# A change to a kernel

A Trainium2 kernel in raw Bass. Each change is traced through the code before it is run; then its result is given, and at the end why.

## The inputs

From the reference program:

~~~python
D_MODEL = 2048
BATCH = 1
SEQ = 256
DEPTH = 1
H_A = 8
DQK_A = 128
DV_A = 256
D_A = H_A * DV_A
QK_A = H_A * DQK_A
CHUNK = 64
CONV_K = 4
H_B = 16
D_NOPE = 128
D_ROPE = 64
D_HQK = D_NOPE + D_ROPE
D_VB = 128
D_B = H_B * D_VB
Q_LORA = 512
KV_LORA = 512
Q_BLOCK = 128
ROPE_THETA = 10000.0
EPS = 1e-6
NEG_INF = -1e30
SPLIT_SIZES = (QK_A, QK_A, D_A, D_A, H_A, H_A, D_A, Q_LORA, KV_LORA, D_ROPE, D_B, D_MODEL, D_MODEL)
N_IN = sum(SPLIT_SIZES)
MIX_WIDTH = D_MODEL
FOURIER_WIDTH = MIX_WIDTH // 2
N_FOURIER_GROUPS = 4
FOURIER_GROUP_DIM = FOURIER_WIDTH // N_FOURIER_GROUPS
ATTN_WIDTH = MIX_WIDTH - FOURIER_WIDTH
HEAD_DIM = 128
N_HEADS = ATTN_WIDTH // HEAD_DIM
WINDOW_DILATIONS = ((128, 1), (512, 4), (2048, 16))
D_FF = 4 * D_MODEL
IN_WIDTH = FOURIER_WIDTH + 3 * ATTN_WIDTH
RMS_EPS = 1e-6
_drawn_inputs = setup_inputs
def setup_inputs(seed=0):
    out = dict(first_inputs(seed))
    for name, value in second_inputs(seed + 1).items():
        if name != "x":
            out[name + "_2"] = value
    return out
def setup_inputs(seed=0):
    import zlib
    import numpy as np
    out = dict(_drawn_inputs(seed))
    spreads = {}
    factors = {'norm_g': 6.729,
     'mlstm_norm_g': 31.607,
     'q_lat_g': 8.0,
     'kv_lat_g': 8.0,
     'q_norm_g': 8.0,
     'k_norm_g': 8.0,
     'norm_mix_g_2': 19.491,
     'norm_mlp_g_2': 19.856,
     'norm_final_g_2': 7.493}
    for name, (base, spread) in spreads.items():
        noise = np.random.default_rng([zlib.crc32(name.encode()), seed]).standard_normal(out[name].shape)
        drawn = base * np.exp(spread * noise) if base else spread * noise
        out[name] = __import__('jax').numpy.asarray(drawn.astype(out[name].dtype))
    for name, factor in factors.items():
        out[name] = (out[name] * factor).astype(out[name].dtype)
    return out
~~~

## The kernel

This version passes the check below. Parts that the changes do not touch are left out, as marked.

~~~python
import concourse.bass as bass
from concourse import mybir
from contextlib import ExitStack, contextmanager
import numpy as np
P = 128
TOK, TT = 256, 2
D = 2048
KT = D // P
CW = 512
H_A, DK_A, DV_A = 8, 128, 256
H_B, D_NOPE, D_ROPE, D_HQK = 16, 128, 64, 192
H_2, HD_2 = 8, 128
# ... lines 13 to 19 left out
RING = 4
NORM_FULL = 8
NORM_LORA = 2
NORM_UP = 4
UP_W = 256
# ... lines 25 to 35 left out
ORDER_IN = [(0, 2, 1, 3, 5, 4, 6, 7) if at[0] == 2 else (0, 2, 3, 1, 5, 4, 6, 7) for at in SUM_AT_IN]
# ... lines 37 to 55 left out
def place_of(piece):
    if piece < DEEP:
        return piece % RING
    if piece >= PIECES - RING:
        return piece % RING + RING_DEEP
    n = (piece - DEEP) % RING_DEEP
    return RING + n if n < 2 else (DEEP + n - 2) % RING
CONSTS = {}
PARAMS = {}
def _columns(table, names):
    at = 0
# ... lines 67 to 70 left out
N_CONSTS = _columns(CONSTS, [("ident", 128), ("attn_mask", 384), ("ml_mask", 256)])
EARLY = {}
N_EARLY = _columns(EARLY, [("tri", 128), ("ones", 128), ("inv_freq", 32)])
# ... lines 74 to 76 left out
LATENT = ("r0", "v0", "r1", "v1", "k0", "v2", "k1", "v3", "k2", "q0", "k3", "q1", "q2", "q3")
# ... lines 78 to 84 left out
    for g, at in enumerate(((8, 0), (9, 0), (13, 0), (13, 1), (14, 0), (14, 1), (14, 3), (14, 4))):
# ... lines 86 to 92 left out
    def add(self, k=1):
        self.n += k
    def at(self, ahead=0):
        v = self.n + ahead
        return v if self.reg is None else self.reg * self.step + v
# ... lines 98 to 110 left out
def build(nc, stream, x_in, consts_in, early_in, params_in, pos_in, dft_in, alibi_in, fg_in, wf_in, z_store, ga_store, gb_store,
# ... lines 112 to 114 left out
    MUL, ADD, SUB, MAX, MIN = ALU.mult, ALU.add, ALU.subtract, ALU.max, ALU.min
    ctx = ExitStack()
    with ctx:
        base = 16512
        K = 1024
        def place(name, shape, dt, kb):
            return nc.alloc_sbuf_tensor_at(name, shape, dt, offset=base + int(kb * K))
# ... lines 122 to 124 left out
        a_both = place("a_both", [P, KT, 2, TOK], f32r, 64)
        a_hi, a_lo = a_both[:, :, 0, :], a_both[:, :, 1, :]
# ... lines 127 to 182 left out
        hi_places = [w_hi[:, i, :] for i in range(RING)] + [w_hi_deep[:, i, :] for i in range(2)]
        hi_places += [w_hi_end[:, i, :] for i in range(RING)]
        lo_places = [w_lo[:, i, :] for i in range(RING)] + [w_lo_deep[:, i, :] for i in range(2)]
        lo_places += [w_lo_end[:, i, :] for i in range(RING)]
        e_at = 180.25
        early = place("early", [P, N_EARLY], f32, e_at)
        mrow = place("mrow", [8, 2, P + TOK], f32, e_at + 2)
# ... lines 190 to 193 left out
        at = 192.25
        cst = place("cst", [P, N_CONSTS], f32, at)
# ... lines 196 to 198 left out
        at = -(-at * K // 32) * 32 / K
# ... lines 200 to 205 left out
        def little(name, shape, dt=f32):
            nonlocal at
            n = 1
            for s in shape[1:]:
                n *= s
            t = place(name, shape, dt, at)
# ... lines 212 to 222 stand in the diff
        pos_f = little("pos_f", [P, TT])
        ss1 = little("ss1", [P, TT])
        ms1 = little("ms1", [P, TT])
        inv1 = little("inv1", [P, TT])
        ss_l = little("ss_l", [P, 2, TT])
        ms_l = little("ms_l", [P, 2, TT])
        inv_l = little("inv_l", [P, 2, TT])
        ml_ss = little("ml_ss", [P, TT])
        ml_r = little("ml_r", [P, TT])
        ml_t = little("ml_t", [P, TT])
        ml_ms = little("ml_ms", [P, TT])
        ml_f = little("ml_f", [P, TT])
        ss_kr = little("ss_kr", [P, TT])
        ss_q = little("ss_q", [P, TT, H_B])
        ss_qr = little("ss_qr", [P, TT, H_B])
        inv_q = little("inv_q", [P, TT, H_B])
        ss_k = little("ss_k", [P, TT, 4])
        inv_k = little("inv_k", [P, TT, 4])
        nmax = little("nmax", [P, 2, TT])
        nb = little("nb", [P, 2, TT])
        den = little("den", [P, 2, TT])
        rden = little("rden", [P, TT])
        ss2 = little("ss2", [P, TT, 4])
        inv2 = little("inv2", [P, TT])
        inv3 = little("inv3", [P, TT])
# ... lines 248 to 254 stand in the diff
        proj_all = psum("proj", (P, 4, 512))
        proj = [proj_all[:, i, :] for i in range(4)]
        tbank = [psum(f"tbank{i}") for i in range(2)]
        bank_a = psum("bank_a")
        bank_b = psum("bank_b")
        parts = (tbank + [bank_a, bank_b], proj)
        parts_in = ([bank_a, bank_b] + tbank, proj)
        x_banks = tbank + [proj[2], proj[3], bank_a, bank_b] + tbank
        ident = cst[:, CONSTS["ident"]]
# ... lines 264 to 274 left out
        w_rest = sem("w_rest")
        w_used = sem("w_used")
# ... lines 277 to 285 left out
        early_ready = sem("early_ready")
        par_ready = sem("par_ready")
        pos_ready = sem("pos_ready")
        dve_seq = sem("dve_seq")
# ... lines 290 to 292 left out
        pool_init = sem("pool_init")
# ... lines 294 to 303 left out
        m_row = sem("m_row")
# ... lines 305 to 325 left out
        k_rot_clear = sem("k_rot_clear")
# ... lines 327 to 373 left out
        def _(sp):
            ident_cols = CONSTS["ident"]
            sp.dma_start(cst[:, ident_cols], consts_in[:, ident_cols]).then_inc(ident_ready, 16)
            for c in range(4):
                if c == 2:
                    sp.dma_start(raw[:, 0, :], stream[0]).then_inc(raw_landed[0], 16)
                cols = slice(c * CW, (c + 1) * CW)
                sp.dma_start(nat[:, :, cols], x_v[:, :, cols]).then_inc(x_ready[c], 16)
            sp.dma_start(raw[:, 1, :], stream[1]).then_inc(raw_landed[1], 16)
            sp.dma_start(early[:, :], early_in).then_inc(early_ready, 16)
            for u in range(2, RING):
                sp.dma_start(raw[:, u, :], stream[u]).then_inc(raw_landed[u], 16)
            sp.dma_start(cst[:, ident_cols.stop:], consts_in[:, ident_cols.stop:]).then_inc(cst_ready, 16)
            for u in range(RING, UNITS):
                sp.wait_ge(w_rest, FIRST_PIECE[u - RING] + 2)
# ... lines 389 to 391 left out
            for n, c in ((3, 3), (4, 0)):
                cols = slice(c * CW, (c + 1) * CW)
                sp.wait_ge(out_ready, n)
                sp.dma_start(out_v[:, 1, cols], nat[:, 1, cols]).then_inc(stored, 16)
            sp.wait_ge(stored, 16 * 4)
        @block.gpsimd
        def _(pool):
            pool.dma_start(par[:, :], params_in).then_inc(par_ready, 16)
            pool.dma_start(pos_i[:, :], pos_in).then_inc(pos_ready, 16)
# ... lines 401 to 407 stand in the diff
                asked.add()
                pool.wait_ge(pow_asked, asked.at())
                nc.gpsimd.tensor_tensor(dst, src, neg_half[:, 0:width], ALU.pow).then_inc(pow_done, 1)
            flat = lambda ap: ap.rearrange("p a b -> p (a b)")
            power(inv1[:, :], ms1[:, :], TT)
            pool.wait_ge(z_full, 1)
# ... lines 414 to 416 left out
                power(ml_f[:, :], ml_ms[:, :], TT)
            pool.wait_ge(z_full, 2)
            pool.dma_start(ga_store, z2[:, :, :]).then_inc(z_out, 16)
            for h in range(4, H_A):
                power(ml_f[:, :], ml_ms[:, :], TT)
                pool.wait_ge(z_full, 3 + h - 4)
                c = slice((h - 4) * CW, (h - 3) * CW)
                pool.dma_start(gb_store[:, :, c], z1[:, :, c]).then_inc(z_out, 16)
            pool.wait_ge(ml_done, H_A)
            nc.gpsimd.memset(k_rot[1][0:64, :], 0.0).then_inc(k_rot_clear, 1)
            pool.wait_ge(k_rot_clear, 1)
            for name in LATENT:
                h = slice(4 * int(name[1]), 4 * int(name[1]) + 4)
                if name[0] == "k":
                    power(flat(inv_k[:, :, :]), flat(ss_k[:, :, :]), TT * 4)
                if name[0] == "q":
                    asked.add()
                    pool.wait_ge(pow_asked, asked.at())
                    nc.gpsimd.tensor_tensor(inv_q[:, :, h], ss_q[:, :, h],
                                            neg_half[:, 0:TT * 4].rearrange("p (t h) -> p t h", t=TT),
                                            ALU.pow).then_inc(pow_done, 1)
            pool.wait_ge(w_used, RING + FIRST_PIECE[1 + 4 * 30 + 14])
            for c in range(4):
                cols = slice(c * CW, (c + 1) * CW)
                pool.dma_start(yb[:, :, cols], z_store[:, :, cols]).then_inc(yb_in[c], 16)
# ... lines 442 to 444 left out
            pool.wait_ge(w_used, RING + FIRST_PIECE[1 + 4 * 30 + 14 + 4 * 8] + 1)
# ... lines 446 to 452 left out
            pool.wait_ge(w_rest, FIRST_PIECE[SUM_UNITS[-1]] + 4)
# ... lines 454 to 457 left out
        def _(pe):
# ... lines 459 to 485 left out
            def project(hi, lo, k0=0, pieces=NORM_FULL, slot=None, before=None, free=None):
                banks = [proj[2 * (chunk.n % 2) + t] for t in range(TT)]
# ... lines 488 to 491 left out
                for j in range(pieces):
                    if before:
                        before(j)
                    pe.wait_ge(w_rest, piece.at(1))
                    s = place_of(piece.n) if piece.reg is None else piece.n % RING
                    for k in range(2):
                        kt = k0 + 2 * j + k
# ... lines 499 to 505 left out
                    last.then_inc(w_used, 1)
# ... lines 507 to 510 left out
            def turn(buf, ready):
# ... lines 512 to 523 left out
                def before(j):
                    pe.wait_ge(t_by_dve, first[0] + j + 1)
                return tail, head, before
            pe.sem_inc(w_used, RING)
# ... lines 528 to 539 left out
            for j in range(2):
                pe.wait_ge(t_by_dve, 4 * j + 4)
                pe.wait_ge(w_rest, piece.at(1))
                s = piece.n % RING
                for k in range(8):
                    kt = 8 * j + k
                    wh, wl = w_hi[:, s, k * P:(k + 1) * P], w_lo[:, s, k * P:(k + 1) * P]
                    o = proj[0][:, 0:TOK]
                    nc.tensor.matmul(o, wh, a_hi[:, kt, :], start=(kt == 0), stop=False)
                    nc.tensor.matmul(o, wh, a_lo[:, kt, :], start=False, stop=False)
                    last = nc.tensor.matmul(o, wl, a_hi[:, kt, :], start=False, stop=(kt == KT - 1))
                last.then_inc(w_used, 1)
                piece.add()
            chunk.add()
            def gates_slot(j):
                tri, ones = early[:, EARLY["tri"]], early[:, EARLY["ones"]]
                if j == 0:
                    pe.wait_ge(proj_read, 2)
                    for t in range(TT):
                        last = nc.tensor.transpose(bank_b[:, t * P:(t + 1) * P], stg2[:, 0, t * P:(t + 1) * P], ident)
                    last.then_inc(small_t, 1)
                if j == 2:
                    pe.wait_ge(lf_ready, 1)
                    pe.wait_ge(early_ready, 16)
                    nc.tensor.matmul(bank_a[:, 0:8], tri, lf[:, 0, :], start=True, stop=True)
                    nc.tensor.matmul(bank_a[:, 8:16], ones, lf[:, 0, :], start=True, stop=False)
                    nc.tensor.matmul(bank_a[:, 8:16], tri, lf[:, 1, :], start=False, stop=True).then_inc(f_sum, 1)
                if j == 3:
                    pe.wait_ge(a_ready, 1)
                    for t in range(TT):
                        last = nc.tensor.transpose(bank_b[0:8, t * P:(t + 1) * P], a_nat[:, t, :], ident)
                    last.then_inc(a_row, 1)
# ... lines 572 to 578 stand in the diff
                if j == 1:
                    pe.wait_ge(staged, n)
                if j in at:
                    group(from_nat(stg, at.index(j)), by)
            project(a_hi, a_lo, slot=gates_slot)
            for i in range(1, 4):
                project(a_hi, a_lo, slot=lambda j: stg_slot(j, i, at=(1, 3)))
# ... lines 586 to 589 left out
            def weights(ahead, half):
                s = place_of(piece.n + ahead)
                cols = slice(half * CW, (half + 1) * CW)
                return hi_places[s][:, cols], lo_places[s][:, cols]
            def plain_step(kt, whole, hi, lo, first=False):
                for h in range(2):
                    pe.wait_ge(w_rest, piece.at(1))
                    for t in range(TT):
                        tok = slice(t * P, (t + 1) * P)
                        for n in range(2):
                            last = product(whole[2 * t + n], hi[:, kt + h, tok], lo[:, kt + h, tok],
                                           *weights(0, n), first=first and h == 0)
                    last.then_inc(w_used, 1)
                    piece.add()
            def sum_step(kt, whole, mixed, hi, lo, s_hi, s_lo, rest, first, end):
                t0, t1 = slice(0, P), slice(P, TOK)
                a, b = kt, kt + 1
                pe.wait_ge(w_rest, piece.at(1))
                product(mixed[0], hi[:, a, t0], lo[:, a, t0], *weights(0, 0), first=first, end=end)
                product(whole[0], hi[:, b, t0], lo[:, b, t0], *weights(0, 1)).then_inc(w_used, 1)
                piece.add()
                pe.wait_ge(ms_rest, rest)
                pe.wait_ge(w_rest, piece.at(1))
                product(whole[1], s_hi[:, 3, :], s_lo[:, 3, :], *weights(0, 0)).then_inc(w_used, 1)
                piece.add()
                pe.wait_ge(w_rest, piece.at(1))
                product(mixed[1], s_hi[:, 1, :], s_lo[:, 1, :], *weights(0, 0), first=first, end=end)
                product(mixed[3], s_hi[:, 0, :], s_lo[:, 0, :], *weights(0, 1), first=first, end=end).then_inc(w_used, 1)
                piece.add()
                pe.wait_ge(w_rest, piece.at(1))
                product(mixed[2], s_hi[:, 2, :], s_lo[:, 2, :], *weights(0, 0), first=first, end=end)
                product(whole[2], hi[:, b, t1], lo[:, b, t1], *weights(0, 1)).then_inc(w_used, 1)
                piece.add()
            def end_step(kt, whole, hi, lo):
                pe.wait_ge(w_rest, piece.at(2))
# ... lines 625 to 630 left out
                last.then_inc(w_used, 2)
                piece.add(2)
            def pair_in(p):
# ... lines 634 to 640 left out
                for step in range(STEPS):
                    kt = 2 * ORDER_IN[p][step]
# ... lines 643 to 647 left out
                    if step in at:
                        i = at.index(step)
                        sum_step(kt, whole, mixed, a_hi, a_lo, xs_hi[:, i], xs_lo[:, i], i + 1, i == 0, i == len(at) - 1)
                    elif step == STEPS - 1:
                        end_step(kt, whole, a_hi, a_lo)
                    else:
                        plain_step(kt, whole, a_hi, a_lo, first=step == 0)
                chunk.add(2)
            project(a_hi, a_lo, slot=lambda j: stg_slot(j, 4, at=(1, 3)))
            project(a_hi, a_lo)
            for p in range(PAIRS_IN):
                pair_in(p)
            project(a_hi, a_lo, free=(part_read, 5 * (PAIRS_IN - 1) + 1))
            pe.wait_ge(part_read, 5 * PAIRS_IN)
            project(a_hi, a_lo, slot=lambda j: stg_slot(j, 5))
            def mlstm_slot(h):
                def slot(j):
                    if h == 0:
                        stg_slot(j, 6)
                    if j == 1:
                        if h == 0:
                            pe.wait_ge(qk_ready, 8)
                            pe.wait_ge(m_row, 1)
                        wait(pe, ml_done, h)
# ... lines 672 to 678 stand in the diff
                        if h == 0:
                            pe.wait_ge(v_ready, 8)
                            pe.wait_ge(pool_init, 3)
                        pt = stg2[:, 1, 0:384]
                        nc.tensor.matmul(bank_b[:, 0:DV_A + 1], pt[:, 0:P], v_a[:, 0, h, :], start=True, stop=True)
                        nc.tensor.matmul(bank_a[:, 0:DV_A + 1], pt[:, P:2 * P], v_a[:, 0, h, :], start=True, stop=False)
                        nc.tensor.matmul(bank_a[:, 0:DV_A + 1], pt[:, 2 * P:3 * P], v_a[:, 1, h, :], start=False,
                                         stop=True).then_inc(ml_o, 1)
                return slot
            for h in range(H_A):
                project(a_hi, a_lo, slot=mlstm_slot(h))
# ... lines 690 to 704 left out
                    else:
                        if part == 0:
                            a_first.append(by_dve.n)
                        (group_aside if part in ASIDE else lambda src: group(src, by_dve))(from_nat(nat, part))
            pe.wait_ge(ml_done, H_A)
            def scores_b(h):
                wait(pe, s_read, h)
                if h == 0:
                    pe.wait_ge(k_rot_clear, 1)
                pe.wait_ge(k_rot_ready, h + 1)
                tiles = ((0, P, 0), (1, TOK, P))
                for t, keys, to in tiles:
                    nc.tensor.matmul(bank_a[:, to:to + keys], qn_t[:, h, t * P:(t + 1) * P], kn_t[:, h, 0:keys],
                                     start=(t == 0), stop=False)
                for t, keys, to in tiles:
                    last = nc.tensor.matmul(bank_a[:, to:to + keys], qr_t[:, h // 2, t * P:(t + 1) * P],
                                            k_rot[h % 2][:, 0:keys], start=False, stop=(t == TT - 1))
# ... lines 722 to 726 left out
            def values_b(h, n):
# ... lines 728 to 733 left out
                nc.tensor.matmul(bank_b[:, 0:P], pt[:, 0:P], v0, start=True, stop=True)
                nc.tensor.matmul(bank_b[:, P:2 * P], pt[:, P:2 * P], v0, start=True, stop=False)
                nc.tensor.matmul(bank_b[:, P:2 * P], pt[:, 2 * P:3 * P], v1, start=False, stop=True).then_inc(o_done, 1)
# ... lines 737 to 870 left out
                    channels_dft(FG - 1)
                if j == 1:
                    fourier_map(FG - 1)
            m_tail, m_head, m_before = turn(nat, lambda g: pe.wait_ge(res_ready, 8 + 2 * (g // 2 + 1)))
            projection(mix_slot, mix_before, m_tail)
            up = Tally()
# ... lines 877 to 897 stand in the diff
            def project_last():
                wait(pe, proj_read, chunk.at(-1) * 2)
                begin = piece.n
                for t in range(TT):
                    for j in range(NORM_FULL):
                        s = place_of(begin + j)
                        if t == 0:
                            pe.wait_ge(w_rest, piece.at(1))
                            piece.add()
                        for k in range(2):
                            kt, cols = 2 * j + k, slice(k * CW, (k + 1) * CW)
                            mh, ml = m_hi[:, kt, t * P:(t + 1) * P], m_lo[:, kt, t * P:(t + 1) * P]
                            b = proj[2 * (chunk.n % 2) + t]
                            wh, wl = hi_places[s][:, cols], lo_places[s][:, cols]
                            nc.tensor.matmul(b, mh, wh, start=(kt == 0), stop=False)
                            nc.tensor.matmul(b, mh, wl, start=False, stop=False)
                            last = nc.tensor.matmul(b, ml, wh, start=False, stop=(kt == KT - 1))
# ... lines 915 to 940 left out
            for n in range(N_SLABS):
                for c in range(UP_CHUNKS):
# ... lines 943 to 947 left out
                    project_up(slot=(lambda j: (m_head(2), m_head(3)) if j == 1 else None) if first else None,
                               before=(lambda j: m_before(2 * j + 1)) if first else None)
# ... lines 950 to 959 left out
        def _(act):
            piece, done, chunk, tr, seq = Tally(), Tally(), Tally(), Tally(), Tally()
            sums = Tally()
            A = nc.scalar.activation
            def chain(ins):
                ins.then_inc(act_seq, 1)
                seq.add()
                act.wait_ge(act_seq, seq.at())
            def split(n=1):
                for _ in range(n):
# ... lines 970 to 980 left out
                    if not (deep and piece.n >= PIECES - RING):
                        act.wait_ge(w_used, piece.at(RING + 1 - RING_DEEP if deep else 1))
                    s = place_of(piece.n) if piece.reg is None else piece.n % RING
                    A(hi_places[s][:, 0:width], src, ACT.Copy).then_inc(w_rounded, 1)
# ... lines 985 to 992 left out
            def banks():
                act.wait_ge(w_used, done.at(RING))
# ... lines 995 to 1025 left out
            A(stg2[:, 0, 0:TOK], banks()[0][:, 0:TOK], ACT.Copy).then_inc(proj_read, 2)
            def exp_slot(j):
# ... lines 1028 to 1031 left out
                if j == 7:
                    act.wait_ge(m_sum, 1)
                    A(expm[:, :, :], expm[:, :, :], ACT.Exp, scale=-1.0).then_inc(m_exp, 1)
# ... lines 1035 to 1058 left out
            tiles = Tally()
# ... lines 1060 to 1069 left out
            def take_o(p, n):
                act.wait_ge(whole_added, 4 * (p + 1))
                for t in range(TT):
                    if n == 0:
                        act.wait_ge(gated, tiles.at(2))
# ... lines 1075 to 1079 left out
            def take_z(p, n):
                act.wait_ge(whole_added, 4 * (p + 1))
                for t in range(TT):
                    act.wait_ge(gated, tiles.at(2))
# ... lines 1084 to 1088 left out
            def pair_in(p):
                for step in range(STEPS):
                    def slot(j):
# ... lines 1092 to 1097 left out
                        if step == SUM_AT_IN[p][-1] + 1 and j == 0:
                            act.wait_ge(w_used, done.at(RING))
                            if p >= 5:
                                act.wait_ge(gated, tiles.at(2))
# ... lines 1102 to 1111 left out
            for i in range(2):
                def lat_slot(j, i=i):
                    if i == 0 and j < 2:
                        take(PAIRS_IN - 1, j)
                    if i == 0 and j == 4:
                        act.wait_ge(gated, tiles.at(2))
# ... lines 1118 to 1123 left out
            for h in range(H_A):
                def slot(j, h=h):
                    if h == 0 and 1 <= j <= 2:
                        high(lat_hi, 2 + 2 * j, "kv_lat_g", 2 * (j - 1))
                    if j == 1:
                        act.wait_ge(ml_e, 2 * h + 2)
                        A(stg2[:, 0, 0:384], stg2[:, 0, 0:384], ACT.Exp, scale=-1.0).then_inc(ml_w, 1)
# ... lines 1131 to 1178 left out
            def place_key(h):
                if h < H_B:
                    act.wait_ge(t_by_act, copied.at())
                    r = slice(64 * (h % 2), 64 * (h % 2) + 64)
                    A(k_rot[h % 2][r, :], kr_t[r, h // 2, :], ACT.Copy).then_inc(k_rot_ready, 1)
# ... lines 1184 to 1199 left out
            def squares(c):
# ... lines 1201 to 1203 left out
                before = sum(other[0] != "v" for other in LATENT[:c])
                wait(act, squared, before - 1)
# ... lines 1206 to 1208 left out
            for c, name in enumerate(LATENT):
# ... lines 1210 to 1220 left out
                if name[0] == "v":
# ... lines 1222 to 1224 left out
                    A(v_b[:, 1, m * CW:(m + 1) * CW], banks()[1][:, :], ACT.Copy, scale=inv_ckv[:, 1:2]).then_inc(proj_read, 1)
# ... lines 1226 to 1286 left out
            def heads_2(n):
# ... lines 1288 to 1292 left out
                if odd and h + 1 < H_2:
# ... lines 1294 to 1296 left out
                    for t in range(TT):
                        last = A(s[:, t * TOK:(t + 1) * TOK], s[:, t * TOK:(t + 1) * TOK], ACT.Exp,
                                 bias=nmax[:, h % 2, t:t + 1], accum_out=den[:, h % 2, t:t + 1])
                    last.then_inc(p_ready, 1)
            for i in range(2):
                def slot(j, i=i):
# ... lines 1303 to 1309 stand in the diff
                for t, b in enumerate(banks()):
                    A(v2[:, t, i * CW:(i + 1) * CW], b[:, :], ACT.Copy, scale=inv2[:, t:t + 1]).then_inc(proj_read, 1)
            for c in range(2):
                def slot(j, c=c):
                    heads_2(8 * c + j)
                    if c and 5 <= j < 7:
                        high(a_hi, 2 * (j - 5))
# ... lines 1317 to 1320 left out
                for t, b in enumerate(banks()):
                    A(uf[:, t, c * CW:(c + 1) * CW], b[:, :], ACT.Copy, scale=inv2[:, t:t + 1]).then_inc(proj_read, 1)
            split()
            high(a_hi, 4)
# ... lines 1325 to 1328 left out
            def mapped(g):
                act.wait_ge(f_y, g + 1)
                A(a_hi[:, 8 + 2 * g:10 + 2 * g, :], bank_b[:, :].rearrange("p (a b) -> p a b", a=2),
# ... lines 1332 to 1364 left out
            def pair(q):
                for step in range(STEPS):
                    def slot(j):
                        if q % 2 == 0 and step == 0 and j == 0:
                            round_hidden(UP_CHUNKS - 1)
                        if step == SUM_AT[-1] + 1 and j == 0:
                            act.wait_ge(w_used, done.at(RING))
# ... lines 1372 to 1380 left out
            for n in range(N_SLABS):
                for c in range(UP_CHUNKS):
# ... lines 1383 to 1396 left out
                    act.wait_ge(w_used, done.at(RING))
# ... lines 1398 to 1418 left out
            cols = slice(CW, 3 * CW)
            A(nat[:, 1, cols], nat[:, 1, cols], ACT.Copy, scale=inv4[:, 1:2]).then_inc(out_ready_act, 1)
            act.wait_ge(out_ready_act, 1)
            act.dma_start(out_v[:, 1, cols], nat[:, 1, cols]).then_inc(stored, 16)
        @block.vector
        def _(dve):
            piece, done, chunk, tr, seq, his = (Tally() for _ in range(6))
            V = nc.vector
            def chain(ins):
                ins.then_inc(dve_seq, 1)
                seq.add()
                dve.wait_ge(dve_seq, seq.at())
            def split(n=1):
                for _ in range(n):
# ... lines 1433 to 1440 left out
                    V.tensor_tensor(lo_places[s][:, 0:width], src, hi_places[s][:, 0:width].bitcast(f32),
                                    SUB).then_inc(w_rest, 1)
# ... lines 1443 to 1445 left out
            def sum_weights(u):
# ... lines 1447 to 1450 left out
                if i > 1:
                    dve.wait_ge(w_rest, FIRST_PIECE[SUM_UNITS[i - 2]] + 4)
# ... lines 1453 to 1463 left out
            def banks():
                dve.wait_ge(w_used, done.at(RING))
# ... lines 1466 to 1518 left out
            def rope_k():
# ... lines 1520 to 1528 left out
                chain(V.tensor_tensor(d1, d1, d2, SUB))
# ... lines 1530 to 1532 left out
            def gates_slot(j):
                if j == 0:
                    dve.wait_ge(pow_done, 1)
                    dve.wait_ge(small_t, 1)
                    for t in range(TT):
                        last = V.tensor_scalar(sm[:, t, :], bank_b[:, t * P:t * P + 80], inv1[:, t:t + 1], None, MUL)
                    chain(last)
                    bias = par[:, PARAMS["gate_b"]].unsqueeze(1).to_broadcast([P, TT, 16])
                    chain(V.tensor_tensor(sm[:, :, 64:80], sm[:, :, 64:80], bias, ADD))
                    V.scalar_tensor_tensor(lf[:, :, :], sm[:, :, 72:80], -1.0, sm[:, :, 72:80], MUL, MIN).then_inc(gate_in, 1)
                if j == 1:
                    dve.wait_ge(gate_ln, 1)
                    V.scalar_tensor_tensor(lf[:, :, :], sm[:, :, 72:80], 0.0, lf[:, :, :], MIN, SUB).then_inc(lf_ready, 1)
                if j == 2:
                    dve.wait_ge(f_sum, 1)
                    chain(V.tensor_copy(f_nat[:, :, :], bank_a[:, 0:16].rearrange("p (t h) -> p t h", t=2)))
                    V.tensor_tensor(a_nat[:, :, :], sm[:, :, 64:72], f_nat[:, :, :], SUB).then_inc(a_ready, 1)
                if j == 3:
                    dve.wait_ge(a_row, 1)
                    dve.wait_ge(pool_init, 3)
                    chain(V.tensor_copy(mrow[:, 0, P:P + TOK], bank_b[0:8, 0:TOK]))
                if 3 <= j <= 5:
                    for n in ((0, 1), (2, 3, 4), (5, 6, 7))[j - 3]:
# ... lines 1556 to 1563 stand in the diff
                                    ADD).then_inc(m_sum, 1)
            acc = [stg2[:, j, :] for j in range(2)]
            sgm = [z2[:, 0, j * CW:(j + 1) * CW] for j in range(2)]
            cw = PARAMS["conv_w"].start
            def conv_slot(j, i):
                if j in (1, 3):
# ... lines 1570 to 1574 left out
                    for n in range(4):
                        for f in range(2):
# ... lines 1577 to 1583 left out
                            if n < 3:
                                last.then_inc(dve_seq, 1)
                                seq.add()
                        if n < 3:
                            dve.wait_ge(dve_seq, seq.at())
# ... lines 1589 to 1609 left out
            def rest_of_x_sums(i):
                dve.wait_ge(ms_rounded, i + 1)
                V.tensor_tensor(xs_lo[:, i, :, :], xs[:, :, :], xs_hi[:, i, :, :].bitcast(f32), SUB).then_inc(ms_rest, 1)
# ... lines 1613 to 1621 left out
            tiles = Tally()
            def take_o(n):
# ... lines 1624 to 1626 left out
                for t in range(TT):
                    tiles.add()
                    dve.wait_ge(sig, tiles.at())
# ... lines 1630 to 1632 left out
                    dve.wait_ge(gated, tiles.at(2))
                    dve.sem_inc(proj_read, 1)
            def take_z(n):
                i = (tiles.n - 8) // 2
                for t in range(TT):
                    tiles.add()
                    dve.wait_ge(sig, tiles.at())
                    V.scalar_tensor_tensor(z1[:, t, i * CW:(i + 1) * CW], joined[:, 2 * t + n, :], inv1[:, t:t + 1],
                                           (stg, stg2)[n][:, t, :], MUL, MUL).then_inc(gated, 1)
                    dve.wait_ge(gated, tiles.at(2))
# ... lines 1643 to 1646 left out
            def join_mixed(p, part):
                mixed, m = parts_in[1 - p % 2], joined
                if part == 0:
# ... lines 1650 to 1653 left out
                    V.tensor_tensor(m[:, 1, :], mixed[1][:, :], m[:, 2, :], ADD).then_inc(dve_seq, 1)
# ... lines 1655 to 1658 left out
            def join_whole(p):
                whole = parts_in[p % 2]
                dve.wait_ge(dve_seq, seq.at())
                dve.wait_ge(part_read, 5 * p + 1)
                for i, o in enumerate(END_ORDER):
                    if i < 3:
                        dve.wait_ge(part_done, 3 * p + i + 1)
                    else:
                        dve.wait_ge(w_used, done.at(RING + 2))
                    V.tensor_tensor(joined[:, o, :], whole[o][:, :], joined[:, o, :],
                                    SUB if o in (1, 2) else ADD).then_inc(part_read, 1)
# ... lines 1670 to 1685 left out
            def v_slot(j, i):
# ... lines 1687 to 1690 left out
                elif j in (1, 5):
                    if j == 1:
                        dve.wait_ge(early_ready, 16)
# ... lines 1694 to 1711 left out
            for h in range(H_A):
                def slot(j, h=h):
# ... lines 1714 to 1719 left out
                    if j == 1:
                        dve.wait_ge(ml_s, h + 1)
                        V.scalar_tensor_tensor(e[:, 0:TOK], bank_b[:, 0:TOK], a_nat[:, 0, h:h + 1], mask, SUB,
                                               MAX).then_inc(ml_e, 1)
                        V.scalar_tensor_tensor(e[:, TOK:384], bank_b[:, P:TOK], a_nat[:, 1, h:h + 1], mask[:, 0:P], SUB,
                                               MAX).then_inc(ml_e, 1)
                    if j == 2:
                        dve.wait_ge(ml_w, h + 1)
                        V.scalar_tensor_tensor(pt, bank_a[:, 0:384], DK_A ** -0.5, e, MUL, MUL).then_inc(ml_p, 1)
                    if j == 4:
# ... lines 1730 to 1732 left out
                        for t, b in enumerate((bank_b, bank_a)):
                            V.tensor_scalar(ml_t[:, t:t + 1], b[:, DV_A:DV_A + 1], -1.0, None, MUL).then_inc(dve_seq, 1)
                            seq.add()
                        dve.wait_ge(dve_seq, seq.at())
# ... lines 1737 to 1752 left out
            dve.wait_ge(w_used, done.at(RING))
# ... lines 1754 to 1835 left out
            def heads_b(n):
                h, odd = divmod(n, 2)
                if not odd:
# ... lines 1839 to 1847 left out
                    V.tensor_tensor(s, bank_a[:, 0:384], cst[:, CONSTS["attn_mask"]], ADD).then_inc(s_read, 1)
                    dve.wait_ge(s_read, h + 1)
                    V.tensor_reduce(nmax[:, h % 2, 0:1], s[:, 0:P], AX.X, MAX, negate=True).then_inc(dve_seq, 1)
# ... lines 1851 to 1883 left out
            for c in range(4):
                def slot(j, c=c):
# ... lines 1886 to 1889 left out
                    if j == 7:
                        for t in range(TT):
                            y = nat[:, t, c * CW:(c + 1) * CW]
                            dve.wait_ge(sig, 8 + 8 + 4 * c + 2 * t + 2)
                            V.tensor_tensor(y, y, stg[:, t, :], MUL).then_inc(dve_seq, 1)
                            seq.add()
                pieces(slot=slot)
                for t, b in enumerate(banks()):
# ... lines 1898 to 1900 left out
                    dve.wait_ge(dve_seq, seq.at())
# ... lines 1902 to 1925 left out
            def heads_2(n):
                h, odd = divmod(n, 2)
                if not odd:
# ... lines 1929 to 1940 left out
                    V.scalar_tensor_tensor(s, bank_a[:, :], HD_2 ** -0.5, alibi[:, h, :], MUL, ADD).then_inc(s_read, 1)
# ... lines 1942 to 1958 left out
            def mapped(g):
                dve.wait_ge(f_hi, g + 1)
                k = slice(8 + 2 * g, 10 + 2 * g)
                V.tensor_tensor(a_lo[:, k, :], bank_b[:, :].rearrange("p (a b) -> p a b", a=2),
                                a_hi[:, k, :].bitcast(f32), SUB).then_inc(f_lo, 1)
# ... lines 1964 to 1989 left out
            def rest_of_hidden(c):
                dve.wait_ge(m_rounded, up.at(c + 1))
                V.tensor_tensor(m_lo[:, 2 * c:2 * c + 2, :].rearrange("p a b -> p (a b)"), stg2[:, c % 2, :],
                                m_hi[:, 2 * c:2 * c + 2, :].rearrange("p a b -> p (a b)").bitcast(f32),
                                SUB).then_inc(m_rest, 1)
# ... lines 1995 to 2002 left out
            def rest_of_sums(i):
                dve.wait_ge(ms_rounded, ms_sums.at(i + 1))
                V.tensor_tensor(ms_lo[:, i, :, :], ms[:, :, :], ms_hi[:, i, :, :].bitcast(f32), SUB).then_inc(ms_rest, 1)
            def add_mixed(q, part):
# ... lines 2007 to 2009 left out
                if part == 0:
                    dve.wait_ge(w_used, done.at(RING))
                    wait(dve, part_read, 5 * (PAIRS_IN + q))
                    dve.wait_ge(m_copied, PAIRS_IN + q + 1)
                    V.scalar_tensor_tensor(out(0, 0), u, inv3_sq[:, 0:1], out(0, 0), MUL, ADD).then_inc(dve_seq, 1)
# ... lines 2015 to 2017 left out
                if part == 1:
                    chain(V.tensor_tensor(u, mixed[3][:, :], u, ADD))
                    V.scalar_tensor_tensor(out(0, 1), w, inv3_neg[:, 0:1], out(0, 1), MUL, ADD).then_inc(dve_seq, 1)
                    seq.add()
                    chain(V.scalar_tensor_tensor(out(1, 0), u, inv3_neg[:, 1:2], out(1, 0), MUL, ADD))
                if part == 2:
                    V.tensor_tensor(w, mixed[1][:, :], u, ADD).then_inc(part_read, 1)
                    dve.wait_ge(part_read, 5 * (PAIRS_IN + q) + 1)
                    V.scalar_tensor_tensor(out(1, 1), w, inv3_sq[:, 1:2], out(1, 1), MUL, ADD).then_inc(dve_seq, 1)
                    seq.add()
            def add_whole(q):
                whole, n1 = parts[q % 2], 2 * (q % 2)
                dve.wait_ge(dve_seq, seq.at())
                for i, o in enumerate(END_ORDER):
# ... lines 2032 to 2034 left out
                    else:
                        dve.wait_ge(w_used, done.at(RING + 2))
# ... lines 2037 to 2066 left out
            for n in range(N_SLABS):
                for c in range(UP_CHUNKS):
# ... lines 2069 to 2092 left out
                    V.scalar_tensor_tensor(s, s, 0.0, s, MAX, MUL).then_inc(up_squared, 1)
# ... lines 2094 to 2176 left out
def _consts():
    early = np.zeros((P, N_EARLY), np.float32)
# ... lines 2179 to 2203 left out
def kernel(**inputs):
# ... lines 2205 to 2207 left out
    consts, early, dft, alibi = _consts()
# ... lines 2209 to 2228 left out
~~~

## The check

Each version is built for the chip and then run in the instruction-level simulator with its race detector on. The run must end, and the outputs must be finite and agree with the reference within bounds. A version can fail by a data race, a semaphore race, a deadlock, NaN or inf, wrong values, a read of memory that it has not written, or a refusal by the build. The simulator fills memory that was never written with NaN and refuses most reads of bytes that still belong to an earlier tile.

## Change 1, to the kernel above

~~~diff
--- before.py
+++ after.py
@@ -212,11 +212,13 @@
             at += -(-n * 4 // 32) * 32 / K
             return t
         neg_half = little("neg_half", [P, 32])
-        e_warm = little("e_warm", [P, 1])
+        pick = little("pick", [P, 8], f32r)
+        e_warm = pick[:, 0:1]
         kr = little("kr", [P, TT, 64])
         cos = little("cos", [P, TT, 32])
         sin = little("sin", [P, TT, 32])
-        m_fin = little("m_fin", [P, TOK])
+        k_even = place("k_even", [P, TOK], f32, at)
+        m_parts = little("m_parts", [P, TOK], f32r)
         a_nat = little("a_nat", [P, TT, 8])
         expm = little("expm", [P, TT, 8])
         pos_i = little("pos_i", [P, TT], i32)
@@ -248,7 +250,7 @@
         inv3_sq = little("inv3_sq", [P, TT])
         inv3_neg = little("inv3_neg", [P, TT])
         inv4 = little("inv4", [P, TT])
-        k_rot = (m_fin[:, :], cst[:, CONSTS["ml_mask"]])
+        k_rot = (k_even[:, :], cst[:, CONSTS["ml_mask"]])
         assert base + at * K <= nc.sbuf_usable_end, (at, nc.sbuf_usable_end)
         def psum(name, shape=(P, 512)):
             return ctx.enter_context(nc.psum_tensor(name, list(shape), f32))
@@ -401,7 +403,6 @@
             nc.gpsimd.memset(neg_half[:, :], -0.5).then_inc(pool_init, 1)
             nc.gpsimd.memset(v_a[:, :, :, DV_A:DV_A + 1], 1.0).then_inc(pool_init, 1)
             nc.gpsimd.memset(mrow[:, :, 0:P], 0.0).then_inc(pool_init, 1)
-            nc.gpsimd.memset(m_fin[:, :], 0.0).then_inc(pool_init, 1)
             pool.wait_ge(pool_init, 1)
             asked = Tally()
             def power(dst, src, width):
@@ -572,7 +573,7 @@
                 if j == 7:
                     pe.wait_ge(m_row, 1)
                     for t in range(TT):
-                        last = nc.tensor.transpose(bank_a[:, 16 + 8 * t:24 + 8 * t], m_fin[0:8, t * P:(t + 1) * P],
+                        last = nc.tensor.transpose(bank_a[:, 16 + 8 * t:24 + 8 * t], mrow[:, 1, P + t * P:P + (t + 1) * P],
                                                    cst[0:8, 0:8])
                     last.then_inc(m_col, 1)
             def stg_slot(j, n, by=by_dve, at=(1, 2)):
@@ -672,7 +673,7 @@
                         q, k = qk_t[:, h, :], qk_t[:, H_A + h, :]
                         nc.tensor.matmul(bank_a[:, 0:TOK], k[:, 0:P], q, start=True, stop=True)
                         nc.tensor.matmul(bank_a[:, TOK:TOK + P], k[:, P:TOK], q[:, P:TOK], start=True, stop=True)
-                        nc.tensor.matmul(bank_b[:, 0:TOK], cst[:, h:h + 1].to_broadcast([P, P]), m_fin[:, :],
+                        nc.tensor.matmul(bank_b[:, 0:TOK], pick[:, h:h + 1].to_broadcast([P, P]), m_parts[:, :],
                                          start=True, stop=True).then_inc(ml_s, 1)
                     if j == 4:
                         pe.wait_ge(ml_p, h + 1)
@@ -877,21 +878,23 @@
             def project_up(slot=None, before=None):
                 banks = [proj[2 * (chunk.n % 2) + f] for f in range(2)]
                 wait(pe, proj_read, chunk.at(-1) * 2)
-                for j in range(NORM_UP):
+                together = 1 if before else 2
+                for j in range(0, NORM_UP, together):
                     if before:
                         before(j)
-                    pe.wait_ge(w_rest, piece.at(1))
-                    s = place_of(piece.n)
-                    tiles = [(4 * j + k, f, slice(k * UP_W + f * P, k * UP_W + (f + 1) * P))
-                             for k in range(4) for f in range(2)]
-                    for kt, f, cols in tiles:
-                        nc.tensor.matmul(banks[f], hi_places[s][:, cols], a_both[:, kt, :, :].rearrange("p s t -> p (s t)"),
-                                         start=(kt == 0), stop=False)
-                    for kt, f, cols in tiles:
-                        last = nc.tensor.matmul(banks[f][:, 0:TOK], lo_places[s][:, cols], a_hi[:, kt, :],
-                                                start=False, stop=(kt == KT - 1))
-                    last.then_inc(w_used, 1)
-                    piece.add()
+                    tiles = [[(4 * (j + i) + k, f, slice(k * UP_W + f * P, k * UP_W + (f + 1) * P))
+                              for k in range(4) for f in range(2)] for i in range(together)]
+                    for i in range(together):
+                        pe.wait_ge(w_rest, piece.at(1 + i))
+                        for kt, f, cols in tiles[i]:
+                            nc.tensor.matmul(banks[f], hi_places[place_of(piece.n + i)][:, cols],
+                                             a_both[:, kt, :, :].rearrange("p s t -> p (s t)"), start=(kt == 0), stop=False)
+                    for i in range(together):
+                        for kt, f, cols in tiles[i]:
+                            last = nc.tensor.matmul(banks[f][:, 0:TOK], lo_places[place_of(piece.n)][:, cols], a_hi[:, kt, :],
+                                                    start=False, stop=(kt == KT - 1))
+                        last.then_inc(w_used, 1)
+                        piece.add()
                     if slot:
                         slot(j)
                 chunk.add()
@@ -1303,7 +1306,7 @@
                     if i == 0 and 1 <= j <= 2:
                         out_group(k2_t[:, 2 + 2 * j:4 + 2 * j, :])
                     if i == 1 and j == 4:
-                        A(e_warm[:, :], neg_half[:, 0:1], ACT.Exp)
+                        A(e_warm, neg_half[:, 0:1], ACT.Exp)
                     if i == 1 and j >= 6:
                         heads_2(j - 8)
                 pieces(slot=slot)
@@ -1556,8 +1559,14 @@
                         a, b = mrow[:, n % 2, :], mrow[:, (n + 1) % 2, :]
                         chain(V.tensor_tensor(b[:, P:P + TOK], a[:, P:P + TOK], a[:, P - 2 ** n:P + TOK - 2 ** n], MAX))
                 if j == 5:
-                    dve.wait_ge(pool_init, 4)
-                    V.tensor_scalar(m_fin[0:8, :], mrow[:, 0, P:P + TOK], 0.0, None, MAX).then_inc(m_row, 1)
+                    m = mrow[:, 1, P:P + TOK]
+                    dve.wait_ge(early_ready, 16)
+                    chain(V.tensor_scalar(m_parts[:, :], early[:, 0:TOK], 0.0, None, MUL))
+                    chain(V.tensor_scalar(m, mrow[:, 0, P:P + TOK], 0.0, None, MAX))
+                    V.tensor_tensor(pick[:, :], cst[:, 0:8], cst[:, 32:40], ADD).then_inc(dve_seq, 1)
+                    seq.add()
+                    chain(V.tensor_copy(m_parts[0:8, :], m))
+                    V.tensor_tensor(m_parts[32:40, :], m, m_parts[0:8, :].bitcast(f32), SUB).then_inc(m_row, 1)
                 if j == 7:
                     dve.wait_ge(m_col, 1)
                     V.tensor_tensor(expm[:, :, :], f_nat[:, :, :], bank_a[:, 16:32].rearrange("p (t h) -> p t h", t=2),
~~~

### Trace

1. Hunks in order.
   - Allocation: `e_warm` becomes column 0 of `pick` [P,8] f32r. `m_fin` becomes `m_parts` (f32r), with `k_even` (f32) at the same address.
   - `k_rot[0]` is now `k_even`.
   - The pool memset of `m_fin` and its `pool_init` increment go away.
   - The PE transpose in slot 7 reads `mrow[:, 1, P...]`.
   - The mLSTM broadcast matmul reads `pick` and `m_parts`.
   - `project_up` takes two pieces at a time when there is no `before`.
   - The ACT warm-up writes `e_warm` without indexing.
   - DVE slot 5 builds `m_parts`, `m` and `pick`.

2. Space. `little` rounds each tensor to 32 bytes. `e_warm` took 4 rounded to 32; `pick` takes 8*4 = 32. `m_parts` is 1024 bytes, as `m_fin` was. `k_even` calls `place(..., at)` without advancing `at`, so it shares the bytes of `m_parts`. Growth is zero bytes.

3. `pool_init`. Three memsets now increment it: `neg_half`, `v_a`, `mrow`. Printed waits ask for 1 (pool), 3 (DVE slot 3) and 3 (PE in mLSTM). The wait for 4 is removed together with its memset. No printed wait exceeds the new total; whether an unprinted one does cannot be read here.

4. DVE slot 5, the source of `m`. The scan runs n = 0..7 with `a = mrow[:, n % 2]` and `b = mrow[:, (n+1) % 2]`. At n=0 it writes half 1, at n=3 half 0, at n=7 it reads half 1 and writes half 0. So `mrow[:, 0]` holds the result, and half 1 is free because each step is chained. `chain(V.tensor_scalar(m, mrow[:, 0, ...], 0.0, None, MAX))` then writes half 1 from half 0: no overlap.

5. Are all rows of `m_parts` written before PE contracts over 128 partitions? `chain(V.tensor_scalar(m_parts[:, :], early[:, 0:TOK], 0.0, None, MUL))` covers all of them. `early` has 128+128+32 = 288 columns, so 0:256 is `tri` and `ones`, loaded by the DMA that `early_ready` 16 closes. Finite values times zero give zero, so neither NaN nor unwritten bytes arise. That write is chained before rows 0:8 and 32:40 are written.

6. Same-engine hazards. The Trainium skill says that a Vector read after write needs a semaphore even on one engine. The `pick` add increments `dve_seq` and `seq.add()` follows without a wait. The next `chain` raises the count again and waits for the total, so both the `pick` add and `tensor_copy(m_parts[0:8, :], m)` have finished. Only then does the subtraction read `m_parts[0:8]`. It increments `m_row`, so `m_row` = 1 implies that zeros, high part, low part, `m` and `pick` are all done.

7. Does DVE read `cst` before its DMA lands? It reads columns 0:8 and 32:40, inside ident 0:128, the part signalled by `ident_ready`. DVE does not print a wait on it here. It has, however, waited on `small_t` and `a_row`, which PE raises after transposes with `ident`. The PE wait on `ident_ready` lies in unprinted lines, but those transposes already depend on it. The order is thus transitive, if that wait is there.

8. Operand legality on DVE. The subtraction takes two SBUF inputs at partition 0 and writes at partition 32. The skill's hang condition concerns inputs in different quadrants; these share quadrant 0. An output in another quadrant than the last Vector output into SBUF makes the instruction held, which costs only time. The `pick` add also has both inputs at partition 0. f32r outputs have the same form as `lo_places[s]`, written with SUB and a bitcast high part.

9. Value of the broadcast. `pick[p,h]` is 1 at p = h (ident column h) and at p = 32+h (ident column 32+h), else 0. The matmul gives `m_parts[h,t] + m_parts[32+h,t]`, the rounded part plus its remainder. Trips: h=0 sums rows 0 and 32, h=3 rows 3 and 35, h=7 rows 7 and 39. Any loss is at most the rounding of the remainder, small against an exponent argument. Both operands are f32r, output 256 fp32 columns in `bank_b`, one bank. The stationary operand has step 0 through `to_broadcast`; the Trainium skill does not say that this is illegal for f32r, nor that it is legal. This stays as residual doubt.

10. Transpose in slot 7. PE waits `m_row` 1, then takes `mrow[:, 1, P + t*P : ...]`, an [8,128] f32 view with the [8,8] identity, into 8 columns of `bank_a`. For t=0 columns 16:24, for t=1 24:32; DVE reads 16:32 after `m_col`. Could something reuse `mrow` before this new PE read? `mrow` spans 182.25 to 185.25 KiB. DVE work after slot 7 follows `m_col`. Lines 190 to 193, which may overlay the area, are left out.

11. Zero rows of `k_rot[0]`. For even h `place_key` writes rows 0:64, so rows 64:128 must be zero. The zeroing in slot 5 covers them, and neither 0:8 nor 32:40 reaches 64. Rows 0:40 carrying `m` are overwritten by the [64, 256] copy. PE's score read follows `m_row`, which it waited for earlier. Against PE's `m_parts` reads, the ACT write stands where it stood against the old `m_fin` reads; ACT's own copies, which its wait on `t_by_act` covers, follow later PE transposes, and PE completes in order.

12. `e_warm`. The Exp writes `pick[:, 0:1]` in the second block's v2 chunk, with `neg_half[:, 0:1]` finite. PE's last `pick` read is h=7 of the mLSTM; by then ACT has consumed many banks PE filled afterwards. Nothing printed reads `pick` later.

13. `project_up`, `together = 2`. NORM_UP is 4, so j = 0, 2. At j=0: wait for piece n, eight hi products with kt 0..3; wait for n+1, kt 4..7; then lo products of n, `w_used` +1, `piece.add()`; lo products of n+1 through `place_of(piece.n)`, now n+1, and +1. At j=2: kt 8..11 and 12..15. `start` occurs only at kt 0, first in each bank, and the narrower lo products accumulate in columns already written. The final `stop` is at kt 15. Each release comes after that piece's hi and lo products, and PE completes in issue order.

14. Can holding piece n until n+1 arrives deadlock? `w_used` starts at RING = 4. A non-deep producer of n+1 needs `w_used` ≥ n+2, so n-2 releases: pieces up to n-3. The deep form needs fewer. Does ACT or DVE wait inside a chunk for the release of n before splitting n+1? The printed `banks()` waits fall at chunk ends, and four pieces divide into whole pairs. The slot bodies in 1383 to 1396 and 2069 to 2092 are left out.

15. Lost slots? A call with j == 1 work is `slot=... if first else None`, and `before=... if first else None` uses the same condition. Hence `together` is 1 there, and j runs 0,1,2,3, so `m_head(2)` and `m_head(3)` still run.

16. Weighing. No printed line yields a failure. The riskiest new access is PE reading `m_parts` and `pick` across all partitions, closed by the chained zeroing and the final `.then_inc(m_row, 1)`. Remaining doubts are the f32r step-0 stationary operand, an unseen overlay of `mrow`, and unseen mid-chunk waits. The forecast is that the version passes.

Verdict before the run: it passes the check (chance of passing: 85 in 100).

### Result

The version read memory that it had not written, or went out of bounds.

~~~text
RuntimeError: Attempt to read data for sbuf tensor k_even_132 (id: 89) accessed memory that's potentially conflicting with
  - m_parts_133 (line 121, 
~~~

## Trying a fix

The message names a read through `k_even_132` (id 89) of bytes that conflict with `m_parts_133`; its text is cut after `line 121`, the `place` helper. Change 1 put both tensors at one address and made `k_rot[0]` a view of `k_even`. `place_key` writes only rows 0:64 of it for even `h`. Rows 64:128 were last written by slot 5's zeroing through `m_parts`, so they still belong to that tensor when `scores_b(0)` reads `k_rot[0][:, 0:keys]`. The deleted memset had written them under the one name `m_fin`. The repair must write zeros through `k_even` after the last mLSTM read of `m_parts`. The Pool code after `ml_done` = `H_A` already does this for `k_rot[1]`, and `scores_b` already waits for it. No other printed pair shows the slip.

~~~diff
--- before.py
+++ after.py
@@ -425,6 +425,7 @@
                 pool.dma_start(gb_store[:, :, c], z1[:, :, c]).then_inc(z_out, 16)
             pool.wait_ge(ml_done, H_A)
+            nc.gpsimd.memset(k_rot[0][64:P, :], 0.0).then_inc(k_rot_clear, 1)
             nc.gpsimd.memset(k_rot[1][0:64, :], 0.0).then_inc(k_rot_clear, 1)
-            pool.wait_ge(k_rot_clear, 1)
+            pool.wait_ge(k_rot_clear, 2)
             for name in LATENT:
                 h = slice(4 * int(name[1]), 4 * int(name[1]) + 4)
@@ -712,5 +713,5 @@
                 wait(pe, s_read, h)
                 if h == 0:
-                    pe.wait_ge(k_rot_clear, 1)
+                    pe.wait_ge(k_rot_clear, 2)
                 pe.wait_ge(k_rot_ready, h + 1)
                 tiles = ((0, P, 0), (1, TOK, P))
~~~

All 128 rows of `k_even` now have a write of their own: rows 64:128 by Pool, rows 0:64 by `place_key`, on disjoint partitions. `ml_done` = 8 follows every PE read of `m_parts`, and PE waits for both clears. Space is unchanged. The new risks are a left-out wait on `k_rot_clear` for 1 and a later fault that the first one hid, such as a numerical one; neither appears in printed lines, so a pass is likely. Chance of passing: 88 in 100.

The patched version passed the check.

The run confirms the cause and the count of 2 on `k_rot_clear`. The patch quiets the check: rows 64:128 get zeros that slot 5 had already put there, now under the name read, so the program computes the same as before; it was not run on a chip. It gives up part of the change, since half of the deleted Pool memset returns, later. The forecast's left-out wait for 1 was a guess at unseen lines.

## Why change 1 failed

The deciding rule is the check's stated refusal of a read of bytes that still belong to an earlier tile. Ownership follows the name that wrote the bytes, and equal contents do not transfer it.

Before the change `k_rot[0]` was `m_fin` itself, so one name did the clearing, carried the mLSTM row and was read by `scores_b`. The reader is likely the matmul on `k_rot[h % 2][:, 0:keys]` at h = 0.

On a chip only the checker objects, by the code: rows 64:128 hold finite values times 0.0, ordered before `m_row`, and nothing printed rewrites them (not run). Numerically the repair adds nothing there.

The trace in hindsight. Step 11 went wrong. It said "The zeroing in slot 5 covers them", taking zeros in the bytes as enough without asking under which tensor they were written. Step 2 had already recorded that `k_even` "shares the bytes of `m_parts`", but only as a space sum. Listing the writers of `k_even` against a matmul operand that takes every partition would have exposed the gap, so the printed code sufficed. Step 3 followed the count of `pool_init` after the removed memset but not that memset's second service to `k_rot[0]`. Step 16 therefore wrongly says that no printed line yields a failure, and it ranks the `m_parts` read as riskiest in place of the `k_even` read. Among the counts that hold are the scan ending in half 0 (step 4), the 3 KiB of `mrow` (step 10) and j = 0, 2 in `project_up` (step 13).

To carry over. When one tensor is split into two that share an address, list for each name the bytes it writes before each read through that name. Values left there by the other name, ordered before the read, can serve on a chip, but this checker refuses most such reads.
